# A change to a kernel

A Trainium2 kernel in raw Bass. Each change is traced through the code before it is run; then its result is given, and at the end why.

## The inputs

From the reference program:

~~~python
D_MODEL = 1024
BATCH = 1
SEQ = 256
DEPTH = 2
N_MEM = 256
HEAD_DIM = 64
MIX_WIDTH = D_MODEL
MEM_HEADS = 4
MEM_WIDTH = MEM_HEADS * HEAD_DIM
MAIN_WIDTH = MIX_WIDTH - MEM_WIDTH
SB_HEADS = MAIN_WIDTH // HEAD_DIM
CONV_WIDTH = 3
D_FF = -(-8 * D_MODEL // (3 * 256)) * 256
N_A_LAYERS = DEPTH // 2
N_B_LAYERS = DEPTH - N_A_LAYERS
BLOCK_Q = 128
EPS = 1e-6
DEPTH_2 = 1
GRID_W = 64
CTX_LEN = 256
N_MOD = 6
SGU_WIDTH = 1024
SGU_CHUNK = 128
SGU_GROUPS = 8
SGU_GROUP_DIM = SGU_WIDTH // SGU_GROUPS
GLA_HEADS = 4
GLA_KEY_DIM = D_MODEL // 2
GLA_VAL_DIM = D_MODEL
GLA_HEAD_K = GLA_KEY_DIM // GLA_HEADS
GLA_HEAD_V = GLA_VAL_DIM // GLA_HEADS
GLA_RANK = 16
GLA_GATE_NORMALIZER = 16.0
GLA_CHUNK = 64
D_FF_2 = 2816
CONV_K = 3
IN_SPLITS = (SGU_WIDTH, SGU_WIDTH, GLA_KEY_DIM, GLA_VAL_DIM, D_MODEL, D_MODEL, GLA_KEY_DIM, GLA_VAL_DIM, 2 * GLA_RANK)
D_IN = sum(IN_SPLITS)
OFF_KVG = sum(IN_SPLITS[:6])
_drawn_inputs = setup_inputs
def setup_inputs(seed=0):
    out = dict(first_inputs(seed))
    for name, value in second_inputs(seed + 1).items():
        if name != "x":
            out[name + "_2"] = value
    return out
def setup_inputs(seed=0):
    import zlib
    import numpy as np
    out = dict(_drawn_inputs(seed))
    spreads = {}
    factors = {'kv_norm': 17.176,
     'ffn_norm': 3.302,
     'mem_norm': 8.0,
     'final_norm': 2.761,
     'ctx_2': 3.027,
     'c_ctx_2': 4.365,
     'b_ada_2': 5.273,
     'sgu_ln_g_2': 26.73,
     'sgu_ln_b_2': 200.0,
     'sgu_b_2': 13.506,
     'gla_w2_2': 3.039,
     'gla_b2_2': 8.0,
     'gla_norm_g_2': 15.176,
     'ffn_conv_b_2': 64.0,
     'norm2_g_2': 5.302}
    for name, (base, spread) in spreads.items():
        noise = np.random.default_rng([zlib.crc32(name.encode()), seed]).standard_normal(out[name].shape)
        drawn = base * np.exp(spread * noise) if base else spread * noise
        out[name] = __import__('jax').numpy.asarray(drawn.astype(out[name].dtype))
    for name, factor in factors.items():
        out[name] = (out[name] * factor).astype(out[name].dtype)
    return out
~~~

## The kernel

This version passes the check below. Parts that the changes do not touch are left out, as marked.

~~~python
from contextlib import ExitStack
import numpy as np
import concourse.bass as bass
from concourse import mybir
P = 128
D = 1024
KC = D // P
T = 256
TT = T // P
FF = 2816
FC = FF // P
HD = 64
# ... lines 13 to 69 left out
VEC_PARTS = [("mem_norm", 8), ("mix0", 8), ("mix1", 8), ("kv", 8), ("ffn0", 8), ("ffn1", 8), ("final", 8),
             ("norm1", 8), ("norm2", 8), ("final2", 8), ("conv", 3 * MC), ("b_ada", NMOD),
             ("gla_b2", 2 * GH), ("gla_g", 8), ("fconv", 9 * FC), ("fconv_b", FC)]
VEC_AT, VEC_N = {}, 0
# ... lines 74 to 95 left out
class Signals:
    def __init__(self, nc, ctx, table):
        self.nc, self.ctx, self.table = nc, ctx, table
        self.sems, self.count, self.value = {}, {}, {}
# ... lines 100 to 104 left out
    def mark(self, name, *index, by=1):
        sem = SEMAPHORE.get(name, name)
        self.count[sem] = self.count.get(sem, 0) + by
        assert (name, *index) not in self.value, (name, index)
        self.value[(name, *index)] = self.count[sem]
        return self.sem(name), by
    def past(self, name, *index):
        return self.sem(name), self.table[(name, *index)] if self.table else 1
class Side:
    def __init__(self, *tasks):
        self.tasks = list(tasks)
    def step(self, times=1):
        for _ in range(times):
# ... lines 118 to 131 left out
def build(nc, table, stream, vec, xT, memT, ctxT, c_rows, sq_consts, masks, scan_mask, sgu_bc, sgu_wT, gla_w2, out):
    pe, act, dve, pool, sp = nc.tensor, nc.scalar, nc.vector, nc.gpsimd, nc.sync
    with ExitStack() as ctx:
# ... lines 135 to 137 left out
        mark, past = signals.mark, signals.past
# ... lines 139 to 148 left out
        consts = sb("consts", [P, 3 * P])
        mask_sb = sb("mask_sb", [P, 3, P], U32)
        scan_m = sb("scan_m", [P, T])
        V = sb("V", [P, VEC_N])
        MOD = sb("MOD", [P, NMOD, 2])
        GS = sb("GS", [P, 3, KC])
        CROW = sb("CROW", [P, D])
        EPS_COL = sb("EPS_COL", [P, 1])[:]
        small = sb("small", [P, 64])
        W2 = sb("W2", [P, 512])
        LR = sb("LR", [P, T])
        ARENA = sb("ARENA", [P, 24832])
        def area(at, *shape):
            n = int(np.prod(shape))
            assert at + n <= 24832
            v = ARENA[:, at:at + n]
            if len(shape) == 1:
                return v
            names = "abc"[:len(shape)]
            return v.rearrange(f"p ({' '.join(names)}) -> p {' '.join(names)}",
                               **{names[i]: shape[i] for i in range(1, len(shape))})
        PS = ctx.enter_context(nc.psum_tensor("PS", [P, 8, 512], F32))
        IDENT, ONES, TRI = (consts[:, k * P:(k + 1) * P] for k in range(3))
        causal = mask_sb[:, 0]
        MEM = area(0, KC, T)
        KM = [area(19712 + 512 * l, 2, T) for l in range(2)]
        VM = [area(20736 + 512 * l, TT, 256) for l in range(2)]
        CTX_ROW = area(2560, D)
        QP = area(0, 2, T)
        CG, CU, CV = area(1024, MC, T), area(5120, MC, T + 2), area(6784, MC, T)
        KS, VS, QB1 = area(21760, MC, T), area(23296, TT, MAIN), area(0, KC, T)
        QM = [QP, QB1[:, MC:KC]]
        EXS, PTS = [area(8448, 8, T), area(11392, 8, T)], [area(10496, 4, 512), area(13440, 4, 512)]
        Y_MEM = [Y, H]
        NB = 3 * P
        HG = 2
        NG = SBH // HG
        IN_FLIGHT = 3
        ZS, LN = area(2048, IN_FLIGHT * HG, NB), area(4352, IN_FLIGHT * HG, NB)
        AM, FMASK = area(6656, SBH, NB), area(11264, P)
        CTX, CSQ = area(15488, KC, T), area(17536, KC, T)
        BC, WS = area(20736, 3, D), area(23808, KC, P)
        UB, VSB = area(0, KC, T), area(2048, TT, D)
        RB, GA, GB = area(4096, KC, T), area(6144, KC, T), area(8192, KC, T)
        KB, QB, VB = area(10240, GH, T), area(11264, GH, T), area(12288, TT, D)
        QD = area(14336, 2, GH, T)
        KI, KD = area(0, 2, GH, T), area(2048, 2, GH, T)
        CKI, CKD = area(6144, 2, GH, T), area(8192, 2, GH, T)
        ST = [area(at, 2 * GH, 256) for at in (16384, 18432, 0, 10240)]
        SC = KD
        SCF = SC.rearrange("p d h (t c) -> p d (h t) c", t=TT)
        LA = SQ[:].rearrange("p (d h) t -> p d h t", d=2)
        KDT = SQ[:].rearrange("p c (a t) -> p (c a) t", a=2)
        RS4 = QD[:, 0]
        DEC = small[:, 32:64].rearrange("p (d h n) -> p d h n", d=2, h=GH)
        IMG, ACC = area(0, ROWS + 2, COLS + 2), area(512, 4, ROWS, COLS)
        OUT = area(0, KC, T)
        H2, Y2 = Y, H
        RS_AT = {"mem0": 1, "mix0": 0, "mix1": 0, "ctx": 1, "final": 0, "norm1": 1, "out": 0}
        def gain(name, c):
            at = VEC_AT[name] + c
            return V[:, at:at + 1]
        SH1, SC1, G1, SH2, SC2, G2 = (lambda c, b=0, k=k: MOD[:, 8 * k + c, b:b + 1] for k in range(6))
        def up_product(j):
            return PS[:, 2 * (j % 2) + 1, T:2 * T]
        def in_flight(g):
            g = g % IN_FLIGHT
            return slice(g * HG, (g + 1) * HG)
        def stick_schedule(group, kept):
            live, g, age = [], 0, 2
            while live or g < NG:
                live = [x for x in live if next(x, "end") != "end"]
                age += 1
                if g < NG and age >= 2 and kept() > g:
                    live.append(group(g))
                    next(live[-1])
                    g, age = g + 1, 0
                yield
        def sync_program():
            sp.dma_start(consts[:], sq_consts).then_inc(*mark("first_in", 0, by=16))
            sp.dma_start(MEM, memT).then_inc(*mark("mem_in", 0, by=16))
            sp.dma_start(V[:], vec).then_inc(*mark("first_in", 1, by=16))
            for i, (kind, n) in enumerate(LOADS):
                if i >= RAW:
                    sp.wait_ge(*past(*freed(i - RAW)))
                sp.dma_start(raw[i % RAW][:], stream[i]).then_inc(*mark(f"loaded{i % RAW}", kind, n, by=16))
                if (kind, n) == ("slot", RING - 1):
                    sp.dma_start(X[:], xT).then_inc(*mark("x_in", by=16))
                if (kind, n) == ("slot", AT["a_c"]):
                    sp.dma_start(CROW[:], c_rows[:, 0]).then_inc(*mark("c_in", 0, by=16))
                    sp.dma_start(CTX_ROW, c_rows[:, 1]).then_inc(*mark("c_in", 1, by=16))
                if (kind, n) == ("slot", AT["ffn0"] + 24):
                    sp.wait_ge(*past("added", 0, KC - 1))
                    sp.dma_start(MEM, memT).then_inc(*mark("mem_in", 1, by=16))
                if (kind, n) == ("slot", AT["w_o1"] + RAW):
                    sp.wait_ge(*past("am", NG - 1))
                    sp.dma_start(CTX_ROW, c_rows[:, 1]).then_inc(*mark("c_in", 2, by=16))
                if (kind, n) == ("slot", AT["b_qm"] + RAW - 1):
                    sp.dma_start(CTX, ctxT).then_inc(*mark("ctx_in", by=16))
            for half in range(2):
                cs = slice(4 * half, 4 * half + 4)
                sp.wait_ge(*past("final", 4 * half + 3))
                sp.dma_start(out[:, cs], OUT[:, cs]).then_inc(*mark("stored", half, by=16))
            sp.wait_ge(*past("stored", 1))
        def pe_program():
            n = 0
            emptied = {}
            def claim(*banks):
                for b in banks:
                    for s in emptied.pop(b, ()):
                        pe.wait_ge(*past(*s))
            def mm3(o, wh, wl, xh, xl, start, stop):
                pe.matmul(o, wh, xh, start=start, stop=False, skip_group_check=True)
                pe.matmul(o, wh, xl, start=False, stop=False, skip_group_check=True)
                return pe.matmul(o, wl, xh, start=False, stop=stop, skip_group_check=True)
            def mm(o, w, x, start=True, stop=True):
                return pe.matmul(o, w, x, start=start, stop=stop, skip_group_check=True)
            def slot():
                pe.wait_ge(*past(lo_by(n), n))
                return n % RING
            def tall(o, h, ready=None):
                nonlocal n
                r = slot()
                for k in range(KC):
                    if ready:
                        pe.wait_ge(*past(*ready[k]))
                    w = slice(k * P, (k + 1) * P)
                    last = mm3(o, w_hi[r][:, w], w_lo[r][:, w], h[0][:, k], h[1][:, k], k == 0, k == KC - 1)
                last.then_inc(*mark("used", n))
                n += 1
            def wide(outs, h, width, part):
                nonlocal n
                r = slot()
                per = D // width
                for kk in range(per):
                    k = part * per + kk
                    w = slice(kk * width, (kk + 1) * width)
                    for t, o in enumerate(outs):
                        tk = slice(t * P, (t + 1) * P)
                        mm(o, h[0][:, k, tk], w_hi[r][:, w], k == 0, False)
                        mm(o, h[1][:, k, tk], w_hi[r][:, w], False, False)
                        last = mm(o, h[0][:, k, tk], w_lo[r][:, w], False, k == KC - 1)
                last.then_inc(*mark("used", n))
                n += 1
            def project(stage, count, h, release, side=None, ready=None, steps=1):
                assert n == AT[stage], (stage, n)
                for i in range(count):
                    b = n % RING
                    claim(b)
                    tall(PS[:, b, 0:T], h, ready if i == 0 else None)
                    emptied[b] = [release(i)]
                    if side:
                        side.step(steps)
            def project_tokens(stage, width, h, banks, release, side, steps=1):
                assert n == AT[stage], (stage, n)
                claim(*banks)
                for part in range(KC * width // D):
                    wide([PS[:, b, 0:width] for b in banks], h, width, part)
# ... lines 307 to 310 left out
            def nothing(count):
                for _ in range(count):
                    yield
            def quarters(tag, at=SQ, b=4):
                claim(b)
                for k in range(KC):
# ... lines 317 to 319 left out
                    last = mm(PS[row:row + 32, b, 0:T], ONES[:, 0:32], at[:, k], k < 4, k >= 4)
                last.then_inc(*mark("quarters", tag))
            def sum_quarters(tag, b=4):
                pe.wait_ge(*past("quartered", tag))
                mm(PS[:, b, 0:T], ONES, RS[:, RS_AT[tag]]).then_inc(*mark("sum", tag))
# ... lines 325 to 328 left out
            def residual_sum(l):
                claim(4)
                pe.wait_ge(*past("sq_sum", l, KC - 1))
                mm(PS[:, 4, 0:T], ONES, SQ[:, 0]).then_inc(*mark("sum", f"res{l}"))
                emptied[4] = [("rs", f"res{l}")]
            def memory_attention(l):
# ... lines 335 to 337 left out
                for h in range(MEMH):
                    c, o = h // 2, HD * (h % 2)
                    for t in range(TT):
                        last = mm(PS[:, bs[h], t * T:(t + 1) * T], q[o:o + HD, c, t * P:(t + 1) * P],
# ... lines 342 to 358 left out
                for h in range(MEMH):
                    pe.wait_ge(*past("ma_pt", l, h))
                    c, o = h // 2, HD * (h % 2)
                    for mt in range(TT):
                        last = mm(PS[o:o + HD, os[c], 0:T], VM[l][:, mt, h * HD:(h + 1) * HD],
# ... lines 364 to 410 left out
            def stick_group(g):
# ... lines 412 to 414 left out
                for i in range(HG):
                    h = g * HG + i
                    c, o = h // 2, HD * (h % 2)
                    mm(PS[:, 4 + i, 0:T], KS[o:o + HD, c, 0:P], QB1[o:o + HD, c, :])
                    last = mm(PS[:, 4 + i, T:NB], KS[o:o + HD, c, P:T], QB1[o:o + HD, c, P:T])
# ... lines 420 to 424 left out
                for i in range(HG):
                    h = g % IN_FLIGHT * HG + i
                    mm(PS[:, 6 + i, 0:T], TRI, LN[:, h, 0:T], True, False)
                    mm(PS[:, 6 + i, P:T], ONES, LN[:, h, T:NB], False, True)
                    last = mm(PS[:, 6 + i, T:NB], TRI, LN[:, h, T:NB])
# ... lines 430 to 432 left out
            def stick_output():
                for c in range(MC):
# ... lines 435 to 438 left out
                    for i in range(2):
                        h, o = 2 * c + i, HD * i
                        ot = PS[o:o + HD, b, (c % 2) * T:(c % 2 + 1) * T]
                        mm(ot, VS[:, 0, h * HD:(h + 1) * HD], AM[:, h, 0:T], c % 2 == 0, False)
                        last = mm(ot[:, P:T], VS[:, 1, h * HD:(h + 1) * HD], AM[:, h, T:NB], False, True)
# ... lines 444 to 465 left out
            def log_decays(s):
                for d in range(2):
                    claim(4 + 2 * d, 5 + 2 * d)
                    pe.wait_ge(*past("lr", s))
                    for hh in range(GH):
                        last = mm(PS[:, 4 + 2 * d + hh // 2, (hh % 2) * T:(hh % 2 + 1) * T],
# ... lines 472 to 487 left out
            def context_states():
# ... lines 489 to 493 left out
                for i in range(2 * GH):
# ... lines 495 to 497 left out
                    for t in range(TT):
                        last = mm(PS[:, b, (i % 2) * 256:(i % 2 + 1) * 256], KDT[:, i * TT + t],
# ... lines 500 to 504 left out
            def spatial_gating():
# ... lines 506 to 508 left out
                for c in range(KC):
                    b = 4 + c // 2
                    if c % 2 == 0:
                        claim(b)
                    for t in range(TT):
                        last = mm(PS[:, b, (c % 2) * T + t * P:(c % 2) * T + (t + 1) * P],
                                  VSB[:, t, c * P:(c + 1) * P], WS[:, c], c % 2 == 0 and t == 0, True)
                    if c % 2 == 0:
                        continue
                    last.then_inc(*mark("sg", c // 2))
                    emptied[b] = [("sg_bias", c // 2, 1)]
                    yield from nothing(2)
            def linear_attention():
                yield from log_decays(1)
                yield from nothing(9)
                yield from transpose_kd(1, KD)
                pe.wait_ge(*past("ki", 1))
                for d in range(2):
                    bs = (4 + 2 * d, 5 + 2 * d)
                    claim(*bs)
                    for i in range(8):
                        tk = slice(i % 2 * P, (i % 2 + 1) * P)
                        last = mm(PS[:, bs[i // 4], (i % 4) * P:(i % 4 + 1) * P], KI[:, d, i // 2, tk],
                                  QD[:, d, i // 2, tk])
                    last.then_inc(*mark("scores", d))
                    emptied[bs[0]] = emptied[bs[1]] = [("sc", d)]
                    yield
                pe.wait_ge(*past("kdt", 1, 1))
                for step in range(GN - 1):
                    for i in range(2 * GH):
                        hh, d = i % GH, i // GH
                        b = 4 + i // 2
                        if i % 2 == 0:
                            claim(b)
                        cn = step if d == 0 else GN - 1 - step
                        t, o = cn // 2, GCH * (cn % 2)
                        last = mm(PS[:, b, (i % 2) * 256:(i % 2 + 1) * 256], KDT[o:o + GCH, i * TT + t],
                                  VB[o:o + GCH, t, hh * 256:(hh + 1) * 256], i % 2 == 0, True)
                        if i % 2 == 0:
                            continue
                        last.then_inc(*mark("kv", step, i // 2))
                        emptied[b] = [("st", step, i)]
                        if i % 4 == 3:
                            yield
                for hh in range(GH):
                    b = 4 + hh
                    claim(b)
                    if hh == 0:
                        pe.wait_ge(*past("sc_sum"))
                        pe.wait_ge(*past("st", GN - 2, 2 * GH - 1))
                    for vc in range(2):
                        v = slice(hh * 256 + vc * P, hh * 256 + (vc + 1) * P)
                        for t in range(TT):
                            mm(PS[:, b, vc * T + t * P:vc * T + (t + 1) * P], VB[:, t, v],
                               SC[:, 0, hh, t * P:(t + 1) * P], vc == 0 and t == 0, False)
                        for d in range(2):
                            for m in range(GN):
                                cn = m if d == 0 else GN - 1 - m
                                last = mm(PS[:, b, vc * T + cn * GCH:vc * T + (cn + 1) * GCH],
                                          ST[m][:, d * GH + hh, vc * P:(vc + 1) * P],
                                          QD[:, d, hh, cn * GCH:(cn + 1) * GCH], False, True)
                    last.then_inc(*mark("gla_o", hh))
                    emptied[b] = [("ob", hh)]
                    yield
                yield
                for hh in range(GH):
                    if hh % 2 == 0:
                        claim(3)
                    if hh == 0:
                        pe.wait_ge(*past("o_sq", 1))
                    for vc in range(2):
                        last = mm(PS[:, 3, (hh % 2) * T:(hh % 2 + 1) * T], ONES, SQ[:, 2 * hh + vc],
                                  vc == 0, vc == 1)
                    if hh % 2:
                        last.then_inc(*mark("sum", f"head{hh // 2}"))
                        emptied[3] = [("rs", f"head{hh // 2}")]
# ... lines 585 to 594 stand in the diff
            project_tokens("mem_v0", 256, Y, (6, 7), ("vm", 0), side)
            project("a_q", 2, H, lambda i: ("qm", 0, i), None, [norm_low("mix0", k) for k in range(KC)])
            side = Side(memory_attention(0))
            project("a_c", MC, H, lambda i: ("c", i), side)
            project("a_u", MC, H, lambda i: ("cu", i), side)
            project("a_b", MC, H, lambda i: ("gated", i), side)
            side.finish()
            y_ready = [("gated_lo", i) for i in range(MC)] + [("ma_lo", 0, c) for c in range(2)]
            project("w_o0", KC, Y, lambda i: ("added", 0, i), None, y_ready)
            ffn(0, Side(nothing(KC + 1)))
            def mix1_norm():
                quarters("mix1")
                yield
                sum_quarters("mix1")
            side = Side(mix1_norm())
            project("mem_k1", 2, Y, lambda i: ("km", 1, i), side, [norm_low("mem1", k) for k in range(KC)])
            project_tokens("mem_v1", 256, Y, (0, 1), ("vm", 1), side)
            side = Side(nothing(KC + 1))
            project("b_qm", 2, H, lambda i: ("qm", 1, i), side, [norm_low("mix1", k) for k in range(KC)], 2)
            kept = 0
            side.tasks[:0] = [nothing(1)]
            side.tasks += [memory_attention(1), stick_schedule(stick_group, lambda: kept)]
            project("b_q", MC, H, lambda i: ("q", i), side, None, 2)
            kv_ready = [norm_low("kv", k) for k in range(KC)]
            for i in range(MC):
                b = n % RING
                claim(b)
                tall(PS[:, b, 0:T], Y, kv_ready if i == 0 else None)
                emptied[b] = [("k", i)]
                kept += 1
                side.step()
            project_tokens("kv_v0", 512, Y, (0, 1), ("vs", 0), side)
            project_tokens("kv_v1", 256, Y, (2, 3), ("vs", 1), side)
            side.finish()
            pe.wait_ge(*past("vs", 1))
            stick_output()
            side = Side(context_rms())
            y_ready = [("so_lo", c // 2) for c in range(MC)] + [("ma_lo", 1, c) for c in range(2)]
            project("w_o1", KC, H, lambda i: ("added", 1, i), side, y_ready)
            side.finish()
            ffn(1, Side(nothing(KC + 1)))
            side = Side(block1_end())
            side.step()
            project("ctx_lr", 1, Y2, lambda i: ("lr", 0), side, [norm_low("ctx", k) for k in range(KC)], 2)
            project("ctx_k", GH, Y2, lambda i: ("kb", 0, i), side, None, 2)
            project_tokens("ctx_v0", 512, Y2, (0, 1), ("vb", 0, 0), side, 2)
            project_tokens("ctx_v1", 512, Y2, (2, 3), ("vb", 0, 1), side, 2)
            side.finish()
            side = Side(context_states())
            project("u", KC, H2, lambda i: ("u", i), side, [norm_low("norm1", k) for k in range(KC)])
            project_tokens("vs0", 512, H2, (0, 1), ("vsb", 0), side)
            project_tokens("vs1", 512, H2, (2, 3), ("vsb", 1), side)
            side.finish()
            side = Side(spatial_gating())
            project("lr", 1, H2, lambda i: ("lr", 1), side)
            project("k", GH, H2, lambda i: ("kb", 1, i), side)
            project("q", GH, H2, lambda i: ("qb", i), side)
            project_tokens("v0", 512, H2, (0, 1), ("vb", 1, 0), side)
            project_tokens("v1", 512, H2, (2, 3), ("vb", 1, 1), side)
            side.finish()
            side = Side(linear_attention())
            project("r", KC, H2, lambda i: ("r", i), side)
            project("ga", KC, H2, lambda i: ("ga", i), side)
            project("gb", KC, H2, lambda i: ("gb", i), side)
            project("br_a", KC, Y2, lambda i: ("br_a", i), side, [("sg_lo", c // 2) for c in range(KC)])
            side.finish()
            project("br_b", KC, H2, lambda i: ("br_b", i), None, [("ob_lo", c // 2) for c in range(KC)])
            project("w_o2", KC, Y2, lambda i: ("added", 2, i), None, [("merged_lo", i) for i in range(KC)])
            residual_sum(2)
            def conv_gate_up(j, ready=None):
                p = j % 2
                claim(2 * p)
                assert n == gate_slot(2, j)
                tall(PS[:, 2 * p, 0:T], H2, ready)
# ... lines 669 to 681 left out
        def act_program():
# ... lines 683 to 732 left out
            def nothing(count):
                for _ in range(count):
                    yield
            def project(stage, count, evac, side=None, steps=1, then=None):
                for i in range(count):
                    evac(i, AT[stage] + i)
                    if then and i == count - 1:
                        then(i)
                    fill()
                    if then and i != count - 1:
# ... lines 743 to 962 left out
            for _ in range(2):
# ... lines 964 to 972 left out
            for _ in range(2):
# ... lines 974 to 1025 left out
            act.dma_start(BC, sgu_bc).then_inc(*mark("late_in", 0, by=16))
            act.dma_start(WS, sgu_wT).then_inc(*mark("late_in", 1, by=16))
# ... lines 1028 to 1117 left out
        def dve_program():
# ... lines 1119 to 1128 left out
            def modulation(a):
# ... lines 1130 to 1146 left out
                if a % KC == KC - 1:
# ... lines 1148 to 1150 left out
                    dve.tensor_tensor(MOD[:, group, 0:both], MOD[:, group, 0:both],
                                      V[:, at:at + KC].unsqueeze(2).to_broadcast([P, KC, both]),
# ... lines 1153 to 1178 left out
            def nothing(count):
                for _ in range(count):
                    yield
            def beside(count, side, steps=1):
                for _ in range(count):
# ... lines 1184 to 1186 left out
            def project(stage, count, evac, side=None, then=None):
                for i in range(count):
                    evac(i, AT[stage] + i)
                    if then and i == count - 1:
                        then(i)
                    fill()
                    if then and i != count - 1:
# ... lines 1194 to 1317 left out
            def scaled_gain(i, k, b, name):
                at = VEC_AT[name]
                dve.scalar_tensor_tensor(GS[:, i], MOD[:, 8 * k:8 * k + 8, b], 1.0, V[:, at:at + 8], ALU.add,
# ... lines 1321 to 1377 left out
            def context_states():
                dve.wait_ge(*past("norm_hi", "norm1", KC - 1))
                yield from log_decays(0, CKI)
                yield from scans(0, CKI, ONES[:, 0:1].to_broadcast([P, T]))
# ... lines 1382 to 1422 left out
                    dve.wait_ge(*past("sg_hi", c // 2))
                    dve.tensor_tensor(Y2[1][:, two], SQ[:, two], Y2[0][:, two],
                                      ALU.subtract).then_inc(*mark("sg_lo", c // 2))
                    yield
            def linear_attention():
                dve.wait_ge(*past("second_in", 3))
                dve.wait_ge(*past("sg_lo", KC // 2 - 1))
                yield from log_decays(1, KI)
                yield from scans(1, KI, scan_m[:])
                for d in range(2):
                    e = 0 if d else GCH - 1
                    b4 = LA[:, d].rearrange("p h (n t) -> p (h n) t", n=GN)
                    k4 = KD[:, d].rearrange("p h (n t) -> p (h n) t", n=GN)
                    dve.wait_ge(*past("scan", 1, d, GH - 1))
                    dve.tensor_tensor(k4, b4[:, :, e:e + 1].to_broadcast([P, GH * GN, GCH]), b4,
                                      ALU.subtract).then_inc(*mark("decay_left", 1, d))
                    yield
                yield
                yield
                for d in range(2):
                    dve.wait_ge(*past("q_exp", d))
                    dve.wait_ge(*past("qb", GH - 1))
                    dve.scalar_tensor_tensor(QD[:, d], QB, float(P) ** -0.5, QD[:, d], ALU.mult,
                                             ALU.mult).then_inc(*mark("qd", d))
                    dve.wait_ge(*past("k_exp", d))
                    dve.tensor_tensor(KI[:, d], KI[:, d], KB, ALU.mult).then_inc(*mark("ki", d))
                    yield
                yield
                yield
                yield
                dve.wait_ge(*past("kdt", 1, 1))
                dve.memset(SC.bitcast(U32), 0).then_inc(*mark("sc_zero"))
                dve.wait_ge(*past("sc_zero"))
                for d in range(2):
                    dve.wait_ge(*past("scores", d))
                    dve.copy_predicated(SCF[:, d], mask_sb[:, 1 + d].unsqueeze(1).to_broadcast([P, 8, P]),
                                        PS[:, 4 + 2 * d:6 + 2 * d].rearrange("p b (i c) -> p (b i) c",
                                                                             i=4)).then_inc(*mark("sc", d))
                    yield
                dve.wait_ge(*past("sc", 1))
                dve.tensor_tensor(SC[:, 0], SC[:, 0], SC[:, 1], ALU.add).then_inc(*mark("sc_sum"))
                dve.wait_ge(*past("dec", 1))
                dve.wait_ge(*past("st0", 1))
                for step in range(GN - 1):
                    for i in range(2 * GH):
                        hh, d = i % GH, i // GH
                        cn = step if d == 0 else GN - 1 - step
                        if i % 2 == 0:
                            dve.wait_ge(*past("kv", step, i // 2))
                            if step:
                                dve.wait_ge(*past("st", step - 1, i + 1))
                        dve.scalar_tensor_tensor(ST[step + 1][:, i], ST[step][:, i], DEC[:, d, hh, cn:cn + 1],
                                                 PS[:, 4 + i // 2, (i % 2) * 256:(i % 2 + 1) * 256], ALU.mult,
                                                 ALU.add).then_inc(*mark("st", step, i))
                        if i % 4 == 3:
                            yield
                yield from nothing(GH)
                yield
                yield
                yield
                for hh in range(GH):
                    two = slice(2 * hh, 2 * hh + 2)
                    dve.wait_ge(*past("r_scaled", hh))
                    dve.tensor_tensor(SQ[:, two], PS[:, 4 + hh].rearrange("p (v t) -> p v t", v=2), RB[:, two],
                                      ALU.mult).then_inc(*mark("ob", hh))
                    if hh:
                        ob_low(hh - 1)
                    yield
                ob_low(GH - 1)
            def ob_low(hh):
                two = slice(2 * hh, 2 * hh + 2)
                dve.wait_ge(*past("ob_hi", hh))
                dve.tensor_tensor(H2[1][:, two], SQ[:, two], H2[0][:, two],
                                  ALU.subtract).then_inc(*mark("ob_lo", hh))
            dve.memset(EPS_COL, EPS).then_inc(*mark("init", 0))
            for _ in range(2):
                fill()
            dve.wait_ge(*past("first_in", 1))
            whole(norms("mem0", MEM, lambda c: gain("mem_norm", c), ("mem0", RS[:, 1]), Y))
            for _ in range(2):
                fill()
            side = Side(norms("mix0", X, lambda c: gain("mix0", c), ("mix0", RS[:, 0]), H, via=CSQ))
            beside(2, side, 5)
            beside(2, side)
            def conv_input(i, s):
                dve.wait_ge(*past("used", s))
                dve.wait_ge(*past("c", i))
                dve.tensor_tensor(CU[:, i, 2:T + 2], PS[:, s % RING, 0:T], CG[:, i],
                                  ALU.mult).then_inc(*mark("cu", i))
            def conv_rest(i):
                dve.wait_ge(*past("conv0", i))
                dve.scalar_tensor_tensor(CV[:, i], CU[:, i, 1:T + 1], gain("conv", MC + i), CV[:, i], ALU.mult,
                                         ALU.add).then_inc(*mark("conv1", i))
                dve.wait_ge(*past("conv1", i))
                dve.scalar_tensor_tensor(CV[:, i], CU[:, i, 2:T + 2], gain("conv", 2 * MC + i), CV[:, i], ALU.mult,
                                         ALU.add).then_inc(*mark("conv2", i))
            def gate_b(i, s):
                dve.wait_ge(*past("used", s))
                dve.wait_ge(*past("conv2", i))
                dve.tensor_tensor(CV[:, i], PS[:, s % RING, 0:T], CV[:, i], ALU.mult).then_inc(*mark("gated", i))
            def gated_low(i):
                dve.wait_ge(*past("gated_hi", i))
                dve.tensor_tensor(Y[1][:, i], CV[:, i], Y[0][:, i], ALU.subtract).then_inc(*mark("gated_lo", i))
            dve.memset(CU[:, :, 0:2], 0.0).then_inc(*mark("cu_zero"))
            beside(2, None)
            side = Side(memory_attention(0))
            beside(MC, side)
            project("a_u", MC, conv_input, side, then=conv_rest)
            project("a_b", MC, gate_b, side, then=gated_low)
            side.finish()
            project("w_o0", KC, residual(0), then=residual_low(0, H, lambda c: gain("ffn0", c)))
            ffn(0, Side(memory_norm()))
            add_down(0)
            side = Side(nothing(2), norms("mix1", X, lambda c: gain("mix1", c), ("mix1", RS[:, 0]), H))
            beside(2, side)
            beside(2, side, KC + 2)
            side = Side(kv_norm())
            beside(2, side, 2)
            kept = 0
            side.tasks[:0] = [nothing(1)]
            side.tasks += [memory_attention(1), stick_schedule(stick_group, lambda: kept)]
            beside(MC, side, 2)
            dve.wait_ge(*past("mask_kept", 1))
            for i in range(MC):
                kept += 1
                fill()
                side.step()
            beside(6, side)
            side.finish()
            stick_output()
            project("w_o1", KC, residual(1), then=residual_low(1, H2, lambda c: gain("ffn1", c)))
            ffn(1, Side(context_norm()))
            side = Side(block1_end())
            side.step()
            beside(13, side, 2)
            side.finish()
            side = Side(context_states())
            beside(16, side)
            side.finish()
            side = Side(spatial_gating())
            beside(17, side)
            side.finish()
            side = Side(linear_attention())
            beside(16, side)
            dve.wait_ge(*past("sig_r"))
            for c in range(KC):
                dve.scalar_tensor_tensor(RB[:, c], RB[:, c], gain("gla_g", c), GB[:, c], ALU.mult,
                                         ALU.mult).then_inc(*mark("silu_r", c))
            beside(KC, side)
            def branch_a(i, s):
                dve.wait_ge(*past("used", s))
                dve.wait_ge(*past("sig_a"))
                dve.tensor_tensor(GA[:, i], PS[:, s % RING, 0:T], GA[:, i], ALU.mult).then_inc(*mark("br_a", i))
            project("br_a", KC, branch_a, side)
# ... lines 1577 to 1615 left out
                fill()
                if j:
                    hidden_low(2, j - 1)
                if j > 1:
                    fill()
            conv_value(FC - 1)
            fill()
            hidden_low(2, FC - 1)
            fill()
            dve.wait_ge(*past("mod", 5))
            add_down(2, lambda c: G2(c))
            dve.wait_ge(*past("rs", "out"))
            for c in range(KC):
                dve.scalar_tensor_tensor(OUT[:, c], X[:, c], gain("final2", c), RS[:, 0], ALU.mult,
                                         ALU.mult).then_inc(*mark("final", c))
        def pool_program():
            n = 0
            def fill():
                nonlocal n
                if n < N_SLOTS and lo_by(n) == "lo_pool":
                    pool.wait_ge(*past("hi", n))
                    pool.tensor_tensor(w_lo[n % RING][:], raw[raw_of("slot", n)][:], w_hi[n % RING][:],
                                       ALU.subtract).then_inc(*mark("lo_pool", n))
                n += 1
            def fills(count, side=None, steps=1):
                for _ in range(count):
                    fill()
                    if side:
                        side.step(steps)
            def nothing(count):
                for _ in range(count):
                    yield
            def norm_lows(tag, dst, via=SQ):
                for c in range(KC + 1):
                    if c and c % 2 == 0:
                        k = c - 1
                        pool.wait_ge(*past("norm_hi", tag, k))
                        pool.tensor_tensor(dst[1][:, k], via[:, k], dst[0][:, k],
                                           ALU.subtract).then_inc(*mark("norm_lo_pool", tag, k))
                    yield
            def whole(task, fills=0):
                left = KC + 1 - fills
                while True:
                    left -= 1
                    if fills and -fills <= left < 0:
                        fill()
                    if next(task, "end") == "end":
                        return
            def square_sum(l, i):
                pool.wait_ge(*past("res_sq", l, i))
                if i > 1:
                    pool.wait_ge(*past("sq_sum", l, i - 1))
                if i:
                    pool.tensor_tensor(SQ[:, 0], SQ[:, 0], SQ[:, i], ALU.add).then_inc(*mark("sq_sum", l, i))
            def output_projection(l, side=None):
                for i in range(KC):
                    if i == KC - 1:
                        square_sum(l, i)
                    fill()
                    if i != KC - 1:
                        square_sum(l, i)
                    if side:
                        side.step()
            def ffn(l):
                for j in range(FC):
                    pool.wait_ge(*past("silu", l, j))
                    pool.tensor_tensor(GF[:], GF[:], RS[:, 0], ALU.mult).then_inc(*mark("silu_rs", l, j))
                    fills(2)
                    if j > 1:
                        fill()
                fills(2)
            def memory_attention():
                yield from nothing(12)
            for i, (dst, src) in enumerate(((mask_sb[:], masks), (scan_m[:], scan_mask), (W2[0:RANK, :], gla_w2[0]),
                                            (W2[32:32 + RANK, :], gla_w2[1]))):
                pool.dma_start(dst, src).then_inc(*mark("second_in", i, by=16))
            pool.wait_ge(*past("first_in", 1))
            fills(2)
            whole(norm_lows("mem0", Y))
            fills(2)
            side = Side(norm_lows("mix0", H, CSQ))
            fills(2, side, 5)
            fills(2, side)
            fills(2 + 3 * MC)
            output_projection(0)
            ffn(0)
            pool.wait_ge(*past("second_in", 3))
            pool.memset(AM.bitcast(U32), 0).then_inc(*mark("mask_kept", 0))
            pool.tensor_copy(FMASK, causal).then_inc(*mark("mask_kept", 1))
            side = Side(nothing(2), norm_lows("mix1", H))
            fills(2, side)
            fills(2, side, KC + 2)
            side = Side(norm_lows("kv", Y))
            fills(2, side, 2)
            side.tasks[:0] = [nothing(1)]
            fills(MC, side, 2)
            fills(MC, side)
            side.finish()
            fills(6)
            output_projection(1)
            ffn(1)
            fills(13)
            def decayed_keys(s, kd):
                for d in range(2):
                    pool.wait_ge(*past("kd_exp", s, d))
                    pool.wait_ge(*past("kb", s, GH - 1))
                    pool.tensor_tensor(kd[:, d], kd[:, d], KB, ALU.mult).then_inc(*mark("kd", s, d))
                    yield
            def context_states():
                yield from nothing(9)
                yield from decayed_keys(0, CKD)
            side = Side(context_states())
            fills(16, side)
            side.finish()
            def spatial_gating():
                pool.wait_ge(*past("late_in", 1))
                yield from nothing(3)
                for t in range(TT):
                    pool.wait_ge(*past("vs_unit", t))
                    pool.tensor_tensor(VSB[:, t], VSB[:, t], BC[:, 0], ALU.mult).then_inc(*mark("vn_scaled", t))
                    pool.wait_ge(*past("vn_scaled", t))
                    pool.tensor_tensor(VSB[:, t], VSB[:, t], BC[:, 1], ALU.add).then_inc(*mark("vn", t))
                    yield
            side = Side(spatial_gating())
            fills(17, side)
            side.finish()
            def linear_attention():
                yield from nothing(10)
                yield from decayed_keys(1, KD)
                yield from nothing(2 + 1 + 2 + 2 + 2 * (GN - 1) + GH + 1 + 2)
                pool.wait_ge(*past("rs", "head1"))
                pool.wait_ge(*past("silu_r", KC - 1))
                for hh in range(GH):
                    two = slice(2 * hh, 2 * hh + 2)
                    pool.tensor_tensor(RB[:, two], RB[:, two], RS4[:, hh:hh + 1].to_broadcast([P, 2, T]),
                                       ALU.mult).then_inc(*mark("r_scaled", hh))
            side = Side(linear_attention())
            fills(4 * KC, side)
            side.finish()
            fills(KC)
            output_projection(2)
            for j in range(FC):
                fill()
                pool.wait_ge(*past("taps", j, 6))
                pool.tensor_tensor(ACC[:, 2 * (j % 2)], ACC[:, 2 * (j % 2)], ACC[:, 2 * (j % 2) + 1],
                                   ALU.add).then_inc(*mark("conv_sum", j))
                fill()
                if j > 1:
                    fill()
            fill()
            fill()
        sync_program()
        pe_program()
        act_program()
# ... lines 1770 to 1772 left out
def _tall(w, first, count):
    return w[:, first * P:(first + count) * P].reshape(KC, P, count, P).transpose(2, 1, 0, 3).reshape(count, P, D)
# ... lines 1775 to 1789 left out
def layout(i):
# ... lines 1791 to 1818 left out
    vec = {
# ... lines 1820 to 1826 left out
    vec = np.ascontiguousarray(np.concatenate([vec[n] for n, _ in VEC_PARTS], axis=1))
    a, b = np.arange(P)[:, None], np.arange(P)[None, :]
    consts = np.concatenate([a == b, a + b >= 0, a >= b], axis=1).astype(np.float32)
# ... lines 1830 to 1834 left out
    return {
        "stream": stream, "vec": vec, "xT": _fm(i["x"][0]), "memT": _fm(i["mem"][0]), "ctxT": _fm(i["ctx_2"][0]),
        "c_rows": np.ascontiguousarray(np.broadcast_to(c2, (P, 2, D))), "sq_consts": consts, "masks": masks, "scan_mask": scan,
# ... lines 1838 to 1841 left out
def kernel(**inputs):
# ... lines 1843 to 1846 left out
    for _ in range(2):
# ... lines 1848 to 1855 left out
~~~

## The check

Each version is built for the chip and then run in the instruction-level simulator with its race detector on. The run must end, and the outputs must be finite and agree with the reference within bounds. A version can fail by a data race, a semaphore race, a deadlock, NaN or inf, wrong values, a read of memory that it has not written, or a refusal by the build. The simulator fills memory that was never written with NaN and refuses most reads of bytes that still belong to an earlier tile.

## Change 1, to the kernel above

~~~diff
--- before.py
+++ after.py
@@ -585,10 +585,17 @@
                         yield
                 yield from nothing(GH)
             H_of = [H, H2, H2]
-            pe.wait_ge(*past("first_in", 1))
+            def warm(count):
+                for _ in range(count):
+                    mm(PS[:, 3, 0:T], ONES, consts[:, 0:T])
+            pe.wait_ge(*past("first_in", 0))
+            warm(10)
             quarters("mem0")
+            warm(4)
             sum_quarters("mem0")
+            warm(6)
             quarters("mix0", CSQ, 5)
+            warm(9)
             sum_quarters("mix0", 5)
             side = Side()
             project("mem_k0", 2, Y, lambda i: ("km", 0, i), side, [norm_low("mem0", k) for k in range(KC)])
~~~

### Trace

1. The diff has one hunk, at the head of the PE program.
 - `pe.wait_ge(*past("first_in", 1))` becomes `pe.wait_ge(*past("first_in", 0))`: same semaphore, lower threshold.
 - New `warm(count)` issues `mm(PS[:, 3, 0:T], ONES, consts[:, 0:T])`: PSUM bank 3, columns 0 to 255, reading `consts`.
 - `warm(10)`, `warm(4)`, `warm(6)`, `warm(9)` stand around the `quarters` and `sum_quarters` calls of mem0 and mix0. They add 29 matmuls and no increments.

2. Operands of `warm`. `ONES` is columns 128 to 255 of `consts`, a [128,128] stationary operand. `consts[:, 0:T]` is [128,256], and `consts` has 384 columns, so the access is in bounds. The output is 256 fp32 = 1024 bytes, half of a 2 KiB bank. `mm` defaults to `start=True, stop=True`, so each call overwrites. The operands are legal for PE.

3. Does bank 3 collide with anything? At this point `emptied` holds nothing for bank 3. `quarters("mem0")` and `sum_quarters("mem0")` use bank 4, and the mix0 pair uses bank 5. The first projection, `mem_k0`, takes `b = n % RING` and starts its output with `k == 0`. The values `warm` leaves are read by no printed line. A later group in bank 3 is also issued by PE, and the Trainium skill's PSUM page states that matmuls start and complete in program order. Any reader waits on a later PE signal, so it stands behind the warm matmuls too. The start flag of each warm call clears bits in bank 3 only, which leaves banks 4 and 5 alone.

4. Does PE lose a needed wait for `V`? The third DMA writes `V`, and its readers in print are `gain` on DVE and the modulation code, with DVE's own `dve.wait_ge(*past("first_in", 1))`. PE's printed matmuls take `consts`, `SQ`, `RS`, `WS`, slots and activations. Nothing there reads `V`, so dropping that part of the wait is harmless in itself.

5. What value does the new wait carry? `mark` does `self.count[sem] = self.count.get(sem, 0) + by` and stores that count. In `sync_program` the first call, `mark("first_in", 0, by=16)`, yields 16. The `mem_in` DMA lies between, under another name. `mark("first_in", 1, by=16)` yields 32. Both use the name `first_in`, so `SEMAPHORE.get(name, name)` maps them to one semaphore whatever that table says. The old wait was for 32 and the new one is for 16.

6. Can 16 be reached without `consts` having landed? The sync program issues consts, MEM and V back to back, with no `sp.wait_ge` between them: the first wait there is under `if i >= RAW`, later. Two 16-increments to one semaphore are therefore in flight together. The Trainium skill's DMA page says a DMA's increments come from up to 16 engines finishing independently, that completion is not FIFO per issuing engine, and that with two DMAs sharing a semaphore a wait meant for the first can pass on the second's early completions. For example, 12 increments from `consts` and 4 from `V` make 16 while parts of `consts` are outstanding; or all 16 come from `V`. The threshold 32 had no such ambiguity, since it needs both DMAs complete.

7. Does another wait close it? Between the new wait and the first `warm` matmul there is nothing. `warm(10)` reads `ONES` and the identity columns at once. No printed wait on PE before it proves `consts` landed. The suspicion stands: the wait can be met by increments of either DMA, and the read of `consts` is unordered with its write as a consequence.

8. Comparison with the other shared names in print. `second_in` gets four DMAs, and printed waits ask for index 3, the total. `late_in` is awaited in print at index 1, and `stored` at index 1. The raw loads use separate names, `loaded{i % RAW}`. The index-0 wait on `first_in` breaks that pattern.

9. Deadlock: no increment is added or removed, and 16 is always reached. Wrong values from the warm results: none, by step 3.

10. Ranking. The fault is the ambiguous wait at 16 on `first_in`; the race on `consts` follows from the same place, but the wait comes first. The ambiguity is structural, not a matter of timing, so the detector is expected to report a semaphore race at this wait.

Verdict before the run: it fails with a semaphore race (chance of passing: 8 in 100).

### Result

The version failed with a semaphore race.

~~~text
SemaphoreRace: PE (I-868) waits for semaphore $100 first_in >= 16, which can be met by SP (I-49) (incremented it to 16) and also by SP (I-51) (incremented it to 32): on hardware the wait may pass after either.
~~~

## Trying a fix

Steps 5 and 6 already found this fault. The message's `$100` is `first_in`; SP (I-49) is the `consts` DMA, which brings it to 16, and SP (I-51) is the `V` DMA, which brings it to 32. PE (I-868) is the wait for 16 that the change set. `consts` needs a semaphore of its own.

~~~diff
--- before.py
+++ after.py
@@ -226,5 +226,5 @@
                 yield
         def sync_program():
-            sp.dma_start(consts[:], sq_consts).then_inc(*mark("first_in", 0, by=16))
+            sp.dma_start(consts[:], sq_consts).then_inc(*mark("consts_in", by=16))
             sp.dma_start(MEM, memT).then_inc(*mark("mem_in", 0, by=16))
             sp.dma_start(V[:], vec).then_inc(*mark("first_in", 1, by=16))
@@ -589,5 +589,5 @@
                 for _ in range(count):
                     mm(PS[:, 3, 0:T], ONES, consts[:, 0:T])
-            pe.wait_ge(*past("first_in", 0))
+            pe.wait_ge(*past("consts_in"))
             warm(10)
             quarters("mem0")
~~~

Only the `consts` DMA now increments `consts_in`, so 16 proves that all of it landed, and only `V` remains on `first_in`, where index 1 becomes 16. The warm matmuls still start without waiting for `V`. One more semaphore is needed, and a left-out reader of `consts` that relied on the old total of 32 would now wait for the count of `V` alone. The printed DVE reader of `ONES` comes long after PE signals, so both risks look small. Chance of passing: 85 in 100.

The patched version passed the check.

The run confirms that the private count removes the semaphore race and that the program's left-out readers of `consts` pass too; the patched version was not run on a chip. It cures the fault without extra order, and all 29 warm matmuls remain, as does their start without a wait for `V`. It takes one more semaphore, and the `first_in` waits on DVE and Pool no longer count the `consts` DMA. The two edits were tested only together.

## Why change 1 failed

For a wait for at least a count on a semaphore that several DMAs raise, an increment it did not count is safe only when ordered after the wait or after the increments that it did count. `sync_program` gives the `V` increments neither order: only the MEM DMA, on another name, stands between the two issues, and SP does not wait. Before the change the threshold was the total of both DMAs, so no uncounted increment was left.

A chip would be exposed too: the Trainium skill's DMA page has the engines finish independently, so the engines that are ahead can add `V` increments while others still owe theirs for `consts`. `warm(10)` could then read stale `consts`. Those products are read by no printed line, but no other PE wait on `consts` stands in print before `quarters` uses `ONES`. Lines 317 to 319 of `quarters` are left out and may hold a wait that covers it, so whether its sums are exposed cannot be told from the printed code. Not run on a chip.

The trace in hindsight. The forecast before the first run was right. Step 6 decided it, with step 5 supplying the thresholds. In step 6 the mixture of increments carries the case on a chip. Its last example, all 16 from `V` while `consts` is outstanding, is doubtful: both tiles have 128 partitions and so use all 16 engines, and the Trainium skill's DMA page says that an engine's increment lands only after every earlier write from that engine. Step 3 leaned on left-out lines for what drains bank 3 later; the patched version keeps the same warm matmuls, and its pass settles that doubt for the simulator only. Step 4, on PE reading no `V`, covers the printed lines; the patched version has no `first_in` wait at the head of the PE program, and its pass supports that step.

To carry over. When a wait is lowered to an earlier mark of a semaphore that several DMAs raise, check that each increment the wait no longer counts is ordered after the wait or after the increments that it still counts. Where neither holds, make one of them hold, keep the wait at the total, or give the earlier transfer a semaphore of its own.
